# A change to a kernel

A Trainium2 kernel in raw Bass. Each change is traced through the code before it is run; then its result is given, and at the end why.

## The inputs

From the reference program:

~~~python
D_MODEL = 1024
BATCH = 1
SEQ = 1024
DEPTH = 2
DEC_BATCH = 1
DEC_SEQ = 32
PAST_LEN = 256
CHUNK = 64
Q_BLOCK = 128
N_A = (DEPTH + 1) // 2
N_B = DEPTH - N_A
PLE_DIM = 256
EPS = 1e-6
NEG = -1e30
H_A = 16
Q_RANK = 512
KV_RANK = 256
QK_NOPE = 64
QK_ROPE = 32
V_DIM = 64
ROPE_THETA = 10000.0
MLA_SCALE = (QK_NOPE + QK_ROPE) ** -0.5
H_B = 16
KV_H_B = 4
HD_B = 64
G_B = H_B // KV_H_B
FOX_SCALE = HD_B ** -0.5
FORGET_BIAS = 3.0
D_FF = ((8 * D_MODEL + 3 * 256 - 1) // (3 * 256)) * 256
kernel_name = "yoco_mla_fox_streaming_step"
_drawn_inputs = setup_inputs
def setup_inputs(seed: int = 0) -> dict:
    key = jax.random.key(seed)
    ks = iter(jax.random.split(key, 48))
    def nrm(shape, scale=1.0):
        return scale * jax.random.normal(next(ks), shape, jnp.float32)
    def gain(shape):
        return 1.0 + 0.05 * nrm(shape)
    d = D_MODEL
    return {
        "x_prompt": nrm((BATCH, SEQ, d)),
        "x_sample": nrm((DEC_BATCH, DEC_SEQ, d)),
        "p_prompt": nrm((DEPTH, BATCH, SEQ, PLE_DIM)),
        "p_sample": nrm((DEPTH, DEC_BATCH, DEC_SEQ, PLE_DIM)),
        "cache_ckv": nrm((N_A, DEC_BATCH, PAST_LEN, KV_RANK)),
        "cache_kr": nrm((N_A, DEC_BATCH, PAST_LEN, QK_ROPE)),
        "cache_k": nrm((DEC_BATCH, PAST_LEN, KV_H_B, HD_B)),
        "cache_v": nrm((DEC_BATCH, PAST_LEN, KV_H_B, HD_B)),
        "cache_logf": jax.nn.log_sigmoid(FORGET_BIAS + nrm((DEC_BATCH, PAST_LEN, H_B))),
        "w_dq": nrm((N_A, d, Q_RANK), d ** -0.5),
        "g_q": gain((N_A, Q_RANK)),
        "w_uq": nrm((N_A, Q_RANK, H_A * (QK_NOPE + QK_ROPE)), Q_RANK ** -0.5),
        "w_dkv": nrm((N_A, d, KV_RANK + QK_ROPE), d ** -0.5),
        "g_kv": gain((N_A, KV_RANK)),
        "w_uk": nrm((N_A, KV_RANK, H_A, QK_NOPE), KV_RANK ** -0.5),
        "w_uv": nrm((N_A, KV_RANK, H_A, V_DIM), KV_RANK ** -0.5),
        "w_oa": nrm((N_A, H_A * V_DIM, d), (H_A * V_DIM) ** -0.5),
        "g_shared": gain((d,)),
        "w_kb": nrm((d, KV_H_B * HD_B), d ** -0.5),
        "w_vb": nrm((d, KV_H_B * HD_B), d ** -0.5),
        "w_f": nrm((d, H_B), d ** -0.5),
        "b_f": FORGET_BIAS + 0.5 * nrm((H_B,)),
        "w_qb": nrm((N_B, d, H_B * HD_B), d ** -0.5),
        "w_ob": nrm((N_B, H_B * HD_B, d), (H_B * HD_B) ** -0.5),
        "g_mix_pre": gain((DEPTH, d)),
        "g_mix_post": gain((DEPTH, d)),
        "g_ffn_pre": gain((DEPTH, d)),
        "g_ffn_post": gain((DEPTH, d)),
        "w_gate": nrm((DEPTH, d, D_FF), d ** -0.5),
        "w_up": nrm((DEPTH, d, D_FF), d ** -0.5),
        "w_down": nrm((DEPTH, D_FF, d), D_FF ** -0.5),
        "w_ple": nrm((DEPTH, PLE_DIM, d), PLE_DIM ** -0.5),
        "g_ple_gate": gain((DEPTH, d)),
        "w_ple_gate": nrm((DEPTH, d, d), d ** -0.5),
        "g_ple_post": gain((DEPTH, d)),
    }
def setup_inputs(seed=0):
    import zlib
    import numpy as np
    out = dict(_drawn_inputs(seed))
    spreads = {}
    factors = {'g_ple_gate': 4.271}
    for name, (base, spread) in spreads.items():
        noise = np.random.default_rng([zlib.crc32(name.encode()), seed]).standard_normal(out[name].shape)
        drawn = base * np.exp(spread * noise) if base else spread * noise
        out[name] = __import__('jax').numpy.asarray(drawn.astype(out[name].dtype))
    for name, factor in factors.items():
        out[name] = (out[name] * factor).astype(out[name].dtype)
    return out
~~~

## The kernel

This version passes the check below. Parts that the changes do not touch are left out, as marked.

~~~python
from contextlib import ExitStack
import concourse.bass as bass
from concourse import mybir
F32 = mybir.dt.float32
F32R = mybir.dt.float32r
ACT = mybir.ActivationFunctionType
ALU = mybir.AluOpType
AX = mybir.AxisListType
P = 128
D = 1024
KD = D // P
SEQ, DEC, PAST = 1024, 32, 256
T = SEQ + DEC
TK = T + PAST
NB = 3
TB = T // NB
KB = 4
TKB = TK // KB
KT = (TK + P - 1) // P
H = 16
Q_RANK, KV_RANK, NOPE, ROPE, VD = 512, 256, 64, 32, 64
KVH, HD = 4, 64
# ... lines 23 to 28 left out
UW = 1024
# ... lines 30 to 43 left out
    at = SLOTS.get(name) or SLOTS.get(name[:2])
    return at[u] if at else u % 2
def unit_places():
    first, used, gained, uses = {}, {}, {}, {}
    at, use, gain = 0, [0, 0, 0], [0, 0, 0]
    for name, n, g in LIN:
        first[name], used[name], gained[name] = at, list(use), list(gain)
# ... lines 51 to 63 left out
for _n, _c in GROUPS:
# ... lines 65 to 67 left out
SB, NS = TB // 4, 4
# ... lines 69 to 96 left out
for _s in ("s2", "s3", "s4", "s5", "s6", "s7"):
    SQUARES += [((_s, "post", b), m) for m, b in PLACES] if _s in LIN_OUT else in_turn(_s, "post")
    if _s in ALTERNATE:
# ... lines 100 to 102 left out
SQ_AT = {x: n + 1 for n, x in enumerate(SQUARES)}
# ... lines 104 to 113 left out
        ADD_AT[_x] = (_e, 1 + sum(v[0] == _e for v in ADD_AT.values()))
        RINGS[ring_of(_x[0])].append(_x)
RING_AT = {x: n for r in RINGS.values() for n, x in enumerate(r)}
ORDER = [7, 6, 0, 1, 5, 4, 2, 8, 3]
STEPS = len(ORDER)
PAIR = 2 * STEPS
# ... lines 120 to 131 stand in the diff
OUT_PARTS = sorted([(4, 5, 6, 7), (8,), (0, 1, 2, 3)], key=lambda _t: max(ORDER.index(_i) for _i in _t))
OUT_AFTER = {max(_t, key=ORDER.index): _p for _p, _t in enumerate(OUT_PARTS)}
PART_OF = {_i: _p for _p, _t in enumerate(OUT_PARTS) for _i in _t}
def score_banks(s):
    i = ORDER[s % STEPS]
    return range(S_BANK[i], S_BANK[i] + (KEYS[i] + 511) // 512)
def banks_before(s):
    return next(t for t in range(s - 1, s - STEPS - 1, -1) if set(score_banks(t)) & set(score_banks(s)))
def part_needed(tile, hp):
    if tile != min(OUT_PARTS[PART_OF[tile]], key=ORDER.index):
        return None
# ... lines 143 to 154 stand in the diff
    return p % TURN_SLOTS if p < whole else p - 2 * HC + TURN_SLOTS
def slot_before(c):
    return next(b for b in range(c - 1, c - 2 * HC - 1, -1) if turn_slot(b) == turn_slot(c))
D_AT = [16 + (9 * d) // 2 for d in range(24)]
D_AT1 = [40 + 4 * d for d in range(24)]
D_AT2 = [8 + (7 * d) // 2 for d in range(24)]
# ... lines 161 to 166 left out
def group_at(name, u, b):
    if name in ("dkv", "kr"):
# ... lines 169 to 181 left out
def build_program(nc, io):
    with ExitStack() as ctx:
        base = (nc.sbuf_base + 31) // 32 * 32
        end = nc.sbuf_usable_end
        def at(name, shape, dt, offset):
            n = 4
            for x in shape[1:]:
                n *= x
            n = (n + 31) // 32 * 32
            assert base + offset + n <= end, (name, base + offset + n - end)
            return nc.alloc_sbuf_tensor_at(name, shape, dt, offset=base + offset), offset + n
        res, o = at("residual", [P, KD, T], F32, 0)
        n_off = o
        nh, o = at("act_hi", [P, KD, T], F32R, o)
        nl, o = at("act_lo", [P, KD, T], F32R, o)
        up_h, up_l = n_off + 4 * T * 4, n_off + KD * T * 4 + 4 * T * 4
        stgh, _ = at("stage_hi", [P, 2, TK], F32R, up_h)
        stgl, _ = at("stage_lo", [P, 2, TK], F32R, up_l)
        stvh, _ = at("stage_v_hi", [P, 2, 2, TK // 2], F32R, up_h)
        stvl, _ = at("stage_v_lo", [P, 2, 2, TK // 2], F32R, up_l)
# ... lines 202 to 241 left out
        sp, o = at("post_sums", [P, NB, TB], F32, ffn_end)
# ... lines 243 to 258 left out
        assert o <= ffn_end + rows4 + 8 * TB
        mraw, _ = at("mask_raw", [P, 2 * P], F32, yo + rows4)
        cc, _ = at("cached_latent", [P, 2, PAST], F32, yo + 2 * rows4)
        krf, o = at("rope_key", [P, TK], F32, yo + 6 * rows4)
        krt, o = at("rope_table_k", [P, T], F32, yo + 7 * rows4)
        fz, o = at("forget_z", [H, T], F32, yo + 2 * rows4)
        fe, o = at("forget_e", [H, T], F32, o)
        fu, o = at("forget_u", [H, T], F32, o)
        fl, o = at("forget_l", [H, T], F32, o)
        flog, o = at("forget_log", [H, TK], F32, o)
        assert o <= scr
        fcl, o = at("forget_cum_lo", [H, TK], F32R, yo + 2 * rows4)
# ... lines 271 to 281 stand in the diff
        pr, o = at("probs", [P, sum(KEYS)], F32, o)
# ... lines 283 to 288 stand in the diff
        ptl, o = at("probs_t_lo", [P, TURN_SLOTS, 4, P], F32R, attn_off + 4 * 4 * UW)
        assert o <= yo
        ps = ctx.enter_context(nc.psum_tensor("ps", [P, 8, 512], F32))
        def sem(name):
            return ctx.enter_context(nc.semaphore(name))
        const_in = sem("const_in")
# ... lines 295 to 329 left out
        g_sc, g_sig = sem("gate_scaled"), sem("gate_sigmoid")
        fx_a, fx_v = sem("forget_act"), sem("forget_dve")
        at_qk = [sem("at_qk0"), sem("at_qk1")]
        at_v = [sem("at_v0"), sem("at_v1")]
        bias_one = sem("bias_rows_one")
        cache_out = sem("cache_out")
# ... lines 336 to 341 stand in the diff
        def v_slot(g):
            return (g + 2) % 4
        def v_stage(buf, g, rows):
            return buf[0:rows, v_slot(g) // 2, v_slot(g) % 2, 0:512]
        def v_uses(slot, g):
            return sum(v_slot(x) == slot for x in range(g))
# ... lines 348 to 361 left out
        def root_cols(k):
            return ps[0:SB, 6, NS * (k % 2):NS * (k % 2) + NS]
        def spread_to(kind):
            return ps[:, 6, 64:64 + TB] if kind == "pre" else ps[:, 7, 0:TB]
# ... lines 366 to 368 left out
        def bank(g):
            return (g - GROUP0["pg0"] if g >= GROUP0["pg0"] else g) % LBANKS
        halves_of = {n: (io[n + "_hi"], io[n + "_lo"]) for n in ("kA", "vA", "qA", "kB", "vB", "qB", "kr", "nck")}
        def qk_ready(layer, uses):
            return 16 * (uses * QK_DMAS[layer] + KR_DMAS + layer * (H // 2) * QK_DMAS[0])
# ... lines 374 to 399 stand in the diff
            def load_unit(name, slot, use, unit):
                if not (isinstance(use, int) and use == 0):
                    sp.wait_ge(w_rdy[slot], use)
                sp.dma_start(wraw[:, slot, :], io["units"][unit]).then_inc(w_raw[slot], 16)
            def lin_load(name, j):
                slot, use, _ = USES[name, j]
                load_unit(name, slot, use, UNIT0[name] + j)
            sp.dma_start(gains[:], io["gains"]).then_inc(const_in, 16)
            sp.dma_start(ident[:], io["ident"]).then_inc(const_in, 16)
            for b in range(NB):
                sp.dma_start(res[:, :, cols_of(b)], io["xT"][:, :, cols_of(b)]).then_inc(x_in[b], 16)
                if b == 0:
                    for j in range(2):
                        lin_load("dkv", j)
                    lin_load("kr", 0)
            sp.dma_start(mraw[:], io["masks"]).then_inc(mask_in, 16)
            sp.dma_start(krt[0:2 * ROPE, :], io["krt"]).then_inc(tab_in, 16)
            sp.dma_start(cc[:], io["cckvT"]).then_inc(cache_in, 16)
            sp.dma_start(krf[64:64 + ROPE, T:TK], io["ckrT"]).then_inc(ckr_in, 16)
# ... lines 419 to 421 left out
            sp.dma_start(io["kr_out"], krf[64:64 + ROPE, 0:T]).then_inc(kr_out, 16)
            for j in range(2):
                lin_load("uk", j)
            sp.wait_ge(n_t, T_AT[NORM_AT["s1", "kv", 2] + 1])
            sp.dma_start(io["ckv_out"], y[:, 4:6, :]).then_inc(ckv_out, 16)
# ... lines 427 to 429 left out
            sp.dma_start(cs[:], io["cs"]).then_inc(tab_in, 16)
            def store(slot, dsts, waits):
                for s, v in waits:
                    sp.wait_ge(s, v)
                for dst, src in dsts:
                    sp.dma_start(dst, src.bitcast(F32)).then_inc(st_out[slot], 16)
            def both(name, at, slot, rows, cols):
                hi, lo = halves_of[name]
# ... lines 438 to 442 left out
            for dst, src in zip(halves_of["kr"], (krh, krl)):
                sp.dma_start(dst, src[64:64 + ROPE, :].bitcast(F32)).then_inc(kr_sc, 16)
            lin_load("uq", 0)
            lin_load("uq", 1)
            for g in range(2 * KT):
                half, kt = g // KT, g % KT
                rows = min(P, TK - kt * P)
                sp.wait_ge(lin_ev, GROUP0["uv"] + g + 1)
                for t, buf in zip(halves_of["vA"], (stvh, stvl)):
                    sp.dma_start(t[kt * P:kt * P + rows, half * 512:(half + 1) * 512],
                                 v_stage(buf, g, rows).bitcast(F32)).then_inc(sv_out[v_slot(g)], 16)
# ... lines 454 to 458 left out
            def key_rope(b):
                for tiles, src in zip((kh, kl), halves_of["kr"]):
                    for r in range(2):
                        rows = slice(NOPE + r * ROPE, NOPE + (r + 1) * ROPE)
                        sp.dma_start(tiles[b][rows, :].bitcast(F32), src).then_inc(at_qk[b], 16)
            def qk_load(layer, b, h, kv):
                if layer == 0:
                    parts = [(qh[b][:], halves_of["qA"][0][h]), (ql[b][:], halves_of["qA"][1][h]),
                             (kh[b][0:NOPE, :], io["kA_hi_h"][h]), (kl[b][0:NOPE, :], io["kA_lo_h"][h])]
                else:
                    q_hi, q_lo, k_hi, k_lo = io["qB_hi_h"][h], io["qB_lo_h"][h], io["kB_hi_h"][kv], io["kB_lo_h"][kv]
                    parts = [(qh[b][0:HD, :], q_hi), (qh[b][HD:P, :], q_lo), (ql[b][0:HD, :], q_hi),
                             (kh[b][0:HD, :], k_hi), (kh[b][HD:P, :], k_hi), (kl[b][0:HD, :], k_lo),
                             (kl[b][HD:HD + 1, :], io["nck_hi_h"][h]), (kl[b][HD + 1:HD + 2, :], io["nck_lo_h"][h])]
                assert len(parts) == QK_DMAS[layer]
                for dst, src in parts:
# ... lines 475 to 483 stand in the diff
                    qk_load(layer, b, i * 2 + b, kv)
                    sp.wait_ge(at_pv, i * (2 * HC) + (layer * H * HC + (b - 1) * HC))
                    v_load(layer, b, kv if layer else i * 2 + b)
                if layer:
                    qk_load(1, 1, 1, 0)
# ... lines 489 to 493 left out
                else:
                    for b in range(2):
                        again(1, b, 0)
                    with sp.Fori(1, KVH) as kv:
                        for half in range(2):
                            for b in range(2):
                                again(kv * 2 + half, b, kv)
# ... lines 501 to 508 left out
            for s in range(4):
                sp.wait_ge(sv_out[s], 32 * v_uses(s, 2 * KT))
# ... lines 511 to 523 left out
            def tail_loads(layer):
                name = ("oa", "ob")[layer]
                sp.wait_ge(at_pv, (layer + 1) * H * HC)
                sp.dma_start(praw[:], io["pT"][layer]).then_inc(p_in, 16)
# ... lines 528 to 531 left out
                for h, tile in enumerate((ph, praw)):
                    sp.wait_ge((p_hi, p_lo)[h], layer + 1)
                    for b in range(NB):
                        src = tile[:, :, cols_of(b)]
                        sp.dma_start(io["p_parts"][layer, b, :, h], src.bitcast(F32) if h == 0 else src).then_inc(p_st, 16)
                if layer == 0:
                    sp.wait_ge(w_rdy[2], USED["cache"][2] + 1)
                    for tiles, part in ((wh, "hi"), (wl, "lo")):
                        for m in range(2):
                            sp.dma_start(io[f"kB_{part}"][m * P:(m + 1) * P, T:TK],
                                         tiles[:, 2, m * PAST:(m + 1) * PAST].bitcast(F32)).then_inc(cache_out, 16)
                            sp.dma_start(io[f"vB_{part}"][T + m * P:T + (m + 1) * P, :],
                                         tiles[:, 2, (m + 2) * PAST:(m + 3) * PAST].bitcast(F32)).then_inc(cache_out, 16)
# ... lines 545 to 617 left out
        def _(pool):
# ... lines 619 to 773 left out
        def _(pe):
            def three(out, ah, al, bh, bl, first, last):
                nc.tensor.matmul(out, ah, bh, start=first, stop=False)
                nc.tensor.matmul(out, ah, bl, start=False, stop=False)
                return nc.tensor.matmul(out, al, bh, start=False, stop=last)
# ... lines 779 to 783 left out
            def cols(key):
# ... lines 785 to 790 left out
                for s in range(NS):
                    mm = nc.tensor.matmul(root_cols(k)[:, s:s + 1], sum_tile(key)[:, s * SB:(s + 1) * SB], ones[:, 0:1],
                                          start=True, stop=True)
                mm.then_inc(n_col, 1)
            def spread(key):
# ... lines 796 to 803 left out
                mm = nc.tensor.matmul(spread_to(kind), ones[0:SB, :], diag[0:SB].rearrange("p s t -> p (s t)"),
                                      start=True, stop=True)
                mm.then_inc(n_bc, 1)
            def group(g, slot, xh, xl, c, w=TB, K=KD, m=0, M=P, key=None, among=()):
                bank_free(g)
                out = ps[0:M, bank(g), 0:w]
                for k in range(K):
# ... lines 811 to 816 left out
                    mm = three(out, ah, al, xh[:, k, c:c + w], xl[:, k, c:c + w], k == 0, k == K - 1)
                mm.then_inc(lin_rd, 1)
            def place(name, u, b, M=P, key=None, among=()):
                slot, use, _ = USES[name, u]
# ... lines 821 to 842 left out
            for u in range(2):
                slot, use, _ = USES["uk", u]
# ... lines 845 to 851 left out
            for half in range(2):
                pe.wait_ge(w_rdy[half], USED["uv"][half] + 1)
                for kt in range(KT):
# ... lines 855 to 857 left out
                    for k in range(2):
                        c = slice(kt * P, kt * P + rows)
                        bh, bl = wcols(half, k * 512, 512)
                        mm = three(ps[0:rows, bank(g), :], cvh[:, k, c], cvl[:, k, c], bh, bl, k == 0, k == 1)
                    mm.then_inc(lin_rd, 1)
            pe.wait_ge(n_done, HI_AT[NORM_AT["s1", "q", 2] + 1])
            with pe.Fori(0, 4) as i:
                for s in range(2):
                    pe.wait_ge(w_rdy[s], i + (USED["uq"][s] + 1))
                    for m in range(2):
                        for b in range(NB):
                            n = GROUP0["uq"] + (s * 2 + m) * NB + b
                            pe.wait_ge(lin_ev, i * 12 + (n - (LBANKS - 1)))
                            for k in range(4):
                                ah, al = wcols(s, (m * 4 + k) * P, P)
                                mm = three(ps[:, bank(n), 0:TB], ah, al, nh[:, k, cols_of(b)], nl[:, k, cols_of(b)],
                                           k == 0, k == 3)
                            mm.then_inc(lin_rd, 1)
            def attn_pe(layer):
                base_n = layer * H * STEPS
                pe.wait_ge(lin_ev, GROUP0[("oa", "ob")[layer]])
                def scores(pair_no, s, first):
                    hp, i = s // STEPS, ORDER[s % STEPS]
                    if s % STEPS == 0:
                        pe.wait_ge(at_qk[hp], pair_no * (16 * QK_DMAS[layer]) + qk_ready(layer, 1))
                        if first and layer:
                            pe.wait_ge(bias_one, 1)
                    if not (first and banks_before(s) < 0):
                        pe.wait_ge(at_e, pair_no * PAIR + (base_n + banks_before(s) + 1))
                    qc = slice(i * P, i * P + (P if i < 8 else DEC))
                    M = P if i < 8 else DEC
                    k0, k1 = (0, (i + 1) * P) if i < 8 else (SEQ, TK)
                    buf = S_BANK[i]
# ... lines 891 to 893 left out
                    while c < k1:
                        w = min(512, k1 - c)
                        out = ps[0:M, buf + nb, 0:w]
                        dg = masked and (c + w == k1 if i < 8 else c == k0)
                        if layer == 0:
                            mm = three(out, qh[hp][:, qc], ql[hp][:, qc], kh[hp][:, c:c + w], kl[hp][:, c:c + w],
                                       True, not dg)
                        else:
                            nc.tensor.matmul(out, qh[hp][:, qc], kh[hp][:, c:c + w], start=True, stop=False)
                            mm = nc.tensor.matmul(out, ql[hp][0:HD + 2, qc], kl[hp][0:HD + 2, c:c + w], start=False,
                                                  stop=not dg)
                        if dg:
                            dc = w - P if i < 8 else 0
                            mm = nc.tensor.matmul(ps[0:M, buf + nb, dc:dc + M], ident_r[0:M, 0:M],
                                                  mask_r[0:M, layer, 0:M], start=False, stop=True)
                        c += w
                        nb += 1
# ... lines 911 to 963 stand in the diff
                            turn(i, c, first)
                            if (c >= PV_LAG or not first) and not sample:
                                pv(i, c - PV_LAG, first)
                    if drain:
                        for c in range(-PV_LAG, 0):
# ... lines 969 to 974 left out
            def ple_group(layer, b, m):
                n = 24 * layer + b * KD + m
                slot, use, _ = USES[f"pe{layer}", m // 4]
# ... lines 978 to 984 left out
                for k in range(2):
                    ah, al = wcols(slot, ((m % 4) * 2 + k) * P, P)
                    mm = three(ps[:, 3 + n % 3, 0:TB], ah, al, pb[:, b, 0, k, :], pb[:, b, 1, k, :], k == 0, k == 1)
                mm.then_inc(pe_rd, 1)
            def ffn_pe(layer):
# ... lines 990 to 995 left out
                def down(f, par, d, last=False):
# ... lines 997 to 1005 left out
                    mm = three(ps[:, d % 2 if last else 6 + d % 2, 0:TB], wh[:, 2, m * P:(m + 1) * P],
                               wl[:, 2, m * P:(m + 1) * P], hh[par][:, b * TB:(b + 1) * TB], hl[par][:, b * TB:(b + 1) * TB],
                               True, True)
                    mm.then_inc(fd_rd, 1)
                def products(f, slot, b, n0, among=lambda n: None, key=None, first=False):
                    rd, freed = ((fg_rd, f_sg), (fu_rd, f_u))[slot]
                    if not (first and layer == 0):
                        pe.wait_ge(freed, f * 3 + (3 * f0 + b - 2))
                    for k in range(KD):
                        if key is not None:
                            pe.wait_ge(*lo_ready(key, k))
                        xh, xl = nh[:, k, b * TB:(b + 1) * TB], nl[:, k, b * TB:(b + 1) * TB]
                        ah, al = wcols(slot, k * P, P)
                        for pas, (a, x) in enumerate(((ah, xh), (ah, xl), (al, xh))):
                            mm = nc.tensor.matmul(ps[:, 3 * slot + b, 0:TB], a, x, start=(k == 0 and pas == 0),
                                                  stop=(k == KD - 1 and pas == 2))
                            if k == KD - 1 and pas == 2:
                                mm.then_inc(rd, 1)
                            among(n0 + 3 * k + pas + 1)
# ... lines 1025 to 1061 left out
                def last_tile():
                    f, par = NF - 1, (NF - 1) % 2
                    def among(n):
                        if n in D_AT2:
                            down(f - 1, 1 - par, D_AT2.index(n))
                        if n in E_AT2:
                            down(f, par, E_AT2.index(n), True)
                    for n, (slot, b) in enumerate(LAST_ORDER):
                        pe.wait_ge(w_rdy[slot], f + (u[slot] + 1))
                        products(f, slot, b, 24 * n, among)
                    key = f"s{3 + 3 * layer}"
                    for d in range(KD, 3 * KD):
                        down(f, par, d, True)
                        if d == KD + 4:
                            cols((key, "post", 0))
                        elif d == 2 * KD - 1:
                            spread((key, "post", 0))
                        elif d == 2 * KD + 6:
                            cols((key, "post", 1))
                        if d in (2 * KD + 2, 2 * KD + 4, 2 * KD + 6):
                            ple(0, (d - 2 * KD - 2) // 2)
                    spread((key, "post", 1))
# ... lines 1084 to 1159 left out
            with pe.Fori(0, 4) as i:
                for s in range(2):
                    pe.wait_ge(w_rdy[s], i + (USED["qb"][s] + 1))
                    for b in range(NB):
                        n = GROUP0["qb"] + s * NB + b
                        pe.wait_ge(lin_ev, i * 6 + (n - (LBANKS - 1)))
                        for k in range(KD):
                            ah, al = wcols(s, k * P, P)
                            mm = three(ps[:, bank(n), 0:TB], ah, al, nh[:, k, cols_of(b)], nl[:, k, cols_of(b)],
# ... lines 1169 to 1175 left out
        def _(act):
# ... lines 1177 to 1259 left out
            def hi_of(n, rd, out, src, **kw):
                act.wait_ge(*rd)
                nc.scalar.activation(out, src, ACT.Copy, **kw).then_inc(sp_hi, 1)
# ... lines 1263 to 1291 left out
            for s in range(2):
                act.wait_ge(sv_out[s], 32 * v_uses(s, 2 * KT))
            with act.Fori(0, 4) as i:
                for h in range(4):
                    if h == 1:
                        for s in range(2, 4):
                            act.wait_ge(sv_out[s], 32 * v_uses(s, 2 * KT))
# ... lines 1299 to 1303 left out
            def attn_act(layer):
                base_n, base_c = layer * H * STEPS, layer * H * HC
                def stored():
                    for n in range(2):
                        act.wait_ge(st_out[n], 32 * (4 + 8) + layer * (48 * (1 + 5 - n) + 32 * 4))
                def exps(i, s, first):
                    tile = ORDER[s % STEPS]
                    if first and layer and tile == 0 and s < STEPS:
                        stored()
                    M = P if tile < 8 else DEC
# ... lines 1314 to 1320 stand in the diff
                    act.wait_ge(at_t, i * (2 * HC) + (base_c + c + 1))
                    if not (first and slot_before(c) < 0):
                        act.wait_ge(at_pv, i * (2 * HC) + (base_c + slot_before(c) + 1))
                    for dst, src in turned(c, pth):
                        last = nc.scalar.activation(dst, src, ACT.Copy)
                    last.then_inc(at_hi, 1)
                def outs(i, c):
                    if is_out(c):
                        dst, src, _ = out_part(c, i, nh)
                        act.wait_ge(at_pv, i * (2 * HC) + (base_c + c + 1))
                        nc.scalar.activation(dst, src, ACT.Copy).then_inc(at_ohi, 1)
                def pair(i, first, drain=False):
                    for s in range(T_LAG if drain else PAIR):
# ... lines 1334 to 1346 stand in the diff
                pair(0, True)
                with act.Fori(1, H // 2) as i:
                    pair(i, False)
                pair(H // 2, False, True)
            attn_act(0)
            def split_high(slot, use, free):
# ... lines 1353 to 1355 left out
            def ffn_act(layer):
                f0 = layer * NF
                s, sf = f"s{2 + 3 * layer}", f"s{3 + 3 * layer}"
                def silu(f, b, first=False):
# ... lines 1360 to 1362 left out
                    nc.scalar.activation(sg[:, b, :], ps[:, b, 0:TB], ACT.Silu).then_inc(f_sg, 1)
# ... lines 1364 to 1623 left out
        def _(dve):
            V = nc.vector
# ... lines 1626 to 1650 left out
            def low(key, j0=0, j1=None):
                s, kind, b = key
                c = cols_of(b)
                for j in range(j0, TILES[kind] if j1 is None else j1):
                    dve.wait_ge(n_hi, HI_AT[NORM_AT[key]] + j + 1)
                    hi, lo, raw = {"kv": (cvh, cvl, y[:, 4 + j, c] if kind == "kv" else None),
# ... lines 1657 to 1670 left out
            kv, q = [[("s1", kind, b) for b in range(NB)] for kind in ("kv", "q")]
# ... lines 1672 to 1736 left out
            for m in range(8):
                for b in range(KB):
# ... lines 1739 to 1757 left out
                    elif n == 14:
                        dve.wait_ge(kr_hi, 1)
                        V.tensor_tensor(krl[64:64 + ROPE, :], krf[64:64 + ROPE, :], krh[64:64 + ROPE, :].bitcast(F32),
                                        ALU.subtract).then_inc(kr_lo, 1)
# ... lines 1762 to 1773 left out
            def q_lo(i, n, done):
                h, c = n // NB, slice(n % NB * TB, (n % NB + 1) * TB)
                dve.wait_ge(sp_hi, i * 12 + done + n + 1)
                V.tensor_tensor(stgl[:, h % 2, c], qf[:, n % 2, :], stgh[:, h % 2, c].bitcast(F32),
                                ALU.subtract).then_inc(q_done, 1)
# ... lines 1779 to 1788 left out
            def attention(layer):
                base_n, base_c = layer * H * STEPS, layer * H * HC
                def neg_max(i, s):
                    k, tile = s % STEPS, ORDER[s % STEPS]
                    M = P if tile < 8 else DEC
                    dve.wait_ge(at_s, i * PAIR + (base_n + s + 1))
                    V.tensor_reduce(nmx[0:M, k:k + 1], score_tile(tile), AX.X, ALU.max, negate=True).then_inc(at_nm, 1)
                def invert(i, s, first):
                    k, tile = s % STEPS, ORDER[s % STEPS]
                    M = P if tile < 8 else DEC
                    dve.wait_ge(at_e, i * PAIR + (base_n + s + 1))
                    if not (first and s < STEPS):
                        dve.wait_ge(at_p, i * PAIR + (base_n + s - STEPS + 1))
                    V.reciprocal(rinv[0:M, k:k + 1], rsum[0:M, k:k + 1]).then_inc(at_r, 1)
                def lo(i, c):
                    dve.wait_ge(at_hi, i * (2 * HC) + (base_c + c + 1))
                    for (dst, src), (hi, _) in zip(turned(c, ptl), turned(c, pth)):
                        last = V.tensor_tensor(dst, src, hi.bitcast(F32), ALU.subtract)
                    last.then_inc(at_lo, 1)
                def outs(i, c):
# ... lines 1809 to 1815 stand in the diff
                            neg_max(i, s)
# ... lines 1817 to 1823 stand in the diff
                                outs(i, c - OUT_LAG)
                    if drain:
                        for c in range(-OUT_LAG, 0):
                            outs(i, c)
                pair(0, True)
# ... lines 1829 to 1831 left out
            def ffn(layer):
                f0 = layer * NF
                s, sf = f"s{2 + 3 * layer}", f"s{3 + 3 * layer}"
                def regular(at):
                    return sorted([(p, "down", d) for d, p in enumerate(at)]
                                  + [(24 * (b + 1), "gate", b) for b in range(NB)]
                                  + [(72 + 24 * (b + 1), "mul", b) for b in range(NB)]
                                  + [(108 + 21 * b, "lo", b) for b in range(NB)])
                def down(f, d, first=False, last=False):
                    m, b = d % KD, d // KD
                    c = slice(b * TB, (b + 1) * TB)
                    src = ps[:, d % 2 if last else 6 + d % 2, 0:TB]
                    dve.wait_ge(fd_rd, f * 24 + (24 * f0 + d + 1))
                    if first:
                        V.tensor_copy(y[:, m, c], src).then_inc(f_acc, 1)
                    else:
                        V.tensor_tensor(y[:, m, c], src, y[:, m, c], ALU.add).then_inc(f_acc, 1)
                def gate(f, b):
                    dve.wait_ge(fg_rd, f * 3 + (3 * f0 + b + 1))
                    V.tensor_tensor(ps[:, b, 0:TB], ps[:, b, 0:TB], rsp[:, cols_of(b)], ALU.mult).then_inc(f_g, 1)
# ... lines 1852 to 1858 left out
                def lo(f, par, b):
                    c = cols_of(b)
                    dve.wait_ge(f_hi, f * 3 + (3 * f0 + b + 1))
                    V.tensor_tensor(hl[par][:, c], sg[:, b, :], hh[par][:, c].bitcast(F32), ALU.subtract).then_inc(f_lo, 1)
                def ple_low(j):
                    slot, use, _ = USES[f"pe{layer}", j]
                    dve.wait_ge(w_hi[slot], use + 1)
                    V.tensor_tensor(wl[:, slot, :], wraw[:, slot, :], wh[:, slot, :].bitcast(F32),
                                    ALU.subtract).then_inc(w_rdy[slot], 1)
# ... lines 1868 to 2147 left out
    def cols(m, width=P):
# ... lines 2149 to 2161 left out
    kr = w["w_dkv"][0][:, KV_RANK:]
# ... lines 2163 to 2187 left out
    for name, n, _ in LIN:
# ... lines 2189 to 2202 left out
    cols = {"mix_pre0": eight(w["g_mix_pre"][0], every), "q": eight(w["g_q"][0], [0, 1, 2, 3] * 2),
            "mix_post0": eight(w["g_mix_post"][0], every), "ffn_pre0": eight(w["g_ffn_pre"][0], every),
            "ffn_post0": eight(w["g_ffn_post"][0], every), "ple_gate0": eight(w["g_ple_gate"][0], every),
            "ple_post0": eight(w["g_ple_post"][0], every), "shared": eight(w["g_shared"], every),
            "shared_v": eight(w["g_shared"], [0, 0, 1, 1, 2, 2, 3, 3]),
            "shared_v2": eight(w["g_shared"], [4, 4, 5, 5, 6, 6, 7, 7]),
# ... lines 2209 to 2214 left out
    half = ROPE // 2
# ... lines 2216 to 2246 left out
    io = {n: nc.dram_tensor(n, a.shape, F32, kind="ExternalInput").ap() for n, a in arrays.items()}
    def dram(name, shape, kind="Internal"):
        io[name] = nc.dram_tensor(name, shape, F32, kind=kind).ap()
# ... lines 2250 to 2256 left out
    for part in ("hi", "lo"):
# ... lines 2258 to 2285 left out
~~~

## The check

Each version is built for the chip and then run in the instruction-level simulator with its race detector on. The run must end, and the outputs must be finite and agree with the reference within bounds. A version can fail by a data race, a semaphore race, a deadlock, NaN or inf, wrong values, a read of memory that it has not written, or a refusal by the build. The simulator fills memory that was never written with NaN and refuses most reads of bytes that still belong to an earlier tile.

## Change 1, to the kernel above

~~~diff
--- before.py
+++ after.py
@@ -120,12 +120,19 @@
 T_LAG = 4
 TURN_SLOTS = 4
 PV_LAG, OUT_LAG = 2, 2
+RUNS = [(6, 7), (0, 1), (4, 5), (8,), (2, 3)]
+RUN_STEPS = [5, 5, 6, 6, 7, 8, 9, 10, 11, 12, 12]
+def blocks_of(run):
+    if run == (8,):
+        return [(k, 8) for k in range(3)]
+    a, b = run
+    return [(k, t) for k in range(b) for t in (a, b)] + [(b, b)]
 CHUNKS = []
-for _s in range(PAIR):
-    _i = ORDER[_s % STEPS]
-    _n = 3 if _i == 8 else _i + 1
-    CHUNKS += [(_s, _i, _k, min(4, _n - _k)) for _k in range(0, _n, 4)]
-HC = len(CHUNKS) // 2
+for _run in RUNS:
+    _all = blocks_of(_run)
+    CHUNKS += [(_run, _all[_k:_k + 4], _k == 0, _k + 4 >= len(_all)) for _k in range(0, len(_all), 4)]
+HC = len(CHUNKS)
+assert HC == len(RUN_STEPS)
 KEYS = [(_i + 1) * P for _i in range(8)] + [DEC + PAST]
 S_BANK = {7: 0, 6: 2, 0: 0, 1: 1, 5: 2, 4: 0, 2: 2, 8: 3, 3: 2}
 PROB_AT = {_i: sum(KEYS[:_i]) for _i in range(9)}
@@ -143,12 +150,14 @@
     return (3 * hp + PART_OF[4] + 1 if tile == 8
             else 3 * (hp - 1) + (PART_OF[8] if tile > 3 else PART_OF[0]) + 1)
 def chunk(c):
-    s, i, k0, n = CHUNKS[c % (2 * HC)]
-    last = k0 + n == (3 if i == 8 else i + 1)
-    return s + c // (2 * HC) * PAIR, i, k0, n, last
-def chunks_of(s):
-    at = s // PAIR * 2 * HC
-    return [at + c for c, x in enumerate(CHUNKS) if x[0] == s % PAIR]
+    return CHUNKS[c % HC]
+def step_of(c):
+    return max(ORDER.index(t) for t in chunk(c)[0]) + c // HC * STEPS
+def chunks_at(s):
+    return [h * HC + k for h in (-1, 0, 1) for k, x in enumerate(RUN_STEPS) if h * STEPS + x == s]
+def last_turn(s):
+    tile = ORDER[s % STEPS]
+    return s // STEPS * HC + max(k for k, x in enumerate(CHUNKS) if tile in x[0])
 def turn_slot(c):
     p = c % (2 * HC)
     whole = 2 * HC // TURN_SLOTS * TURN_SLOTS
@@ -271,11 +280,11 @@
         fcum, o = at("forget_cum", [H, TK], F32, o)
         fch, o = at("forget_cum_hi", [H, TK], F32R, o)
         assert o <= yo + 6 * rows4
-        qh, ql, kh, kl, vh, vl = [], [], [], [], [], []
+        qh, ql, kh, kl, vv = [], [], [], [], []
         o = yo
         for b in range(2):
             for tiles, name, shape in ((qh, "q_hi", [P, T]), (ql, "q_lo", [P, T]), (kh, "k_hi", [P, TK]),
-                                       (kl, "k_lo", [P, TK]), (vh, "v_hi", [P, KT, VD]), (vl, "v_lo", [P, KT, VD])):
+                                       (kl, "k_lo", [P, TK]), (vv, "v_both", [P, KT, 2, VD])):
                 tile, o = at(f"{name}{b}", shape, F32R, o)
                 tiles.append(tile)
             assert b or o <= scr
@@ -283,6 +292,7 @@
         nmx, o = at("neg_max", [P, STEPS], F32, o)
         rsum, o = at("row_sum", [P, STEPS], F32, o)
         rinv, o = at("row_inv", [P, STEPS], F32, o)
+        osum, o = at("out_partial", [P, 512], F32, o)
         assert o <= top
         pth, o = at("probs_t_hi", [P, TURN_SLOTS, 4, P], F32R, attn_off + 4 * UW)
         assert o == attn_off + 3 * 4 * UW
@@ -336,6 +346,7 @@
         at_s, at_t, at_pv = sem("at_scores"), sem("at_turned"), sem("at_pv")
         at_nm, at_r, at_p, at_lo, at_olo = (sem("at_negmax"), sem("at_rinv"), sem("at_probs"),
                                             sem("at_pt_lo"), sem("at_o_lo"))
+        at_oadd = sem("at_o_lo_added")
         at_e, at_hi, at_ohi = sem("at_exp"), sem("at_pt_hi"), sem("at_o_hi")
         def cols_of(b):
             return slice(b * TB, (b + 1) * TB)
@@ -374,26 +385,30 @@
         def v_ready(layer, uses):
             return 16 * V_DMAS * (uses + layer * (H // 2))
         def turned(c, buf):
-            _, i, _, n, _ = chunk(c)
+            run, of, _, _ = chunk(c)
+            n = len(of)
             v = ps[:, 4 + c % 2, :].rearrange("p (t q) -> p t q", q=P)
-            if i < 8:
+            if run != (8,):
                 return [(buf[:, turn_slot(c), 0:n, :], v[:, 0:n, :])]
             return [(buf[:, turn_slot(c), 0:2, 0:DEC], v[:, 0:2, 0:DEC]),
                     (buf[0:DEC, turn_slot(c), 2, 0:DEC], v[0:DEC, 2, 0:DEC])]
-        def out_part(c, i, buf):
-            _, tile, _, _, last = chunk(c)
+        def last_tile(c):
+            return max(chunk(c)[0], key=ORDER.index)
+        def out_part(c, i, buf, half=0):
+            tile = last_tile(c)
             hp = c // HC
             rows = slice(64 * (hp % 2), 64 * (hp % 2) + 64)
             pair = i + (-1 if c < 0 else 0)
             part = OUT_AFTER[tile]
-            cols, src = ((slice(SEQ, T), ps[0:VD, 7, 0:DEC]) if tile == 8 else
-                         (slice(512, SEQ), ps[0:VD, 7, :]) if tile > 3 else (slice(0, 512), ps[0:VD, 6, :]))
+            of = slice(half * VD, (half + 1) * VD)
+            cols, src = ((slice(SEQ, T), ps[of, 7, 0:DEC]) if tile == 8 else
+                         (slice(512, SEQ), ps[of, 7, :]) if tile > 3 else (slice(0, 512), ps[of, 6, :]))
             return buf[rows, pair, cols], src, 3 * hp + part + 1
         def score_tile(tile):
             M = P if tile < 8 else DEC
             return ps[0:M, 0:4, :].rearrange("p a b -> p (a b)")[:, 512 * S_BANK[tile]:512 * S_BANK[tile] + KEYS[tile]]
         def is_out(c):
-            return chunk(c)[4] and chunk(c)[1] in OUT_AFTER
+            return chunk(c)[3] and last_tile(c) in OUT_AFTER
         block = ctx.enter_context(nc.Block())
         @block.sync
         def _(sp):
@@ -475,9 +490,9 @@
                     sp.dma_start(dst.bitcast(F32), src).then_inc(at_qk[b], 16)
             def v_load(layer, b, kv):
                 n = "AB"[layer]
-                for tiles, part in ((vh, "hi"), (vl, "lo")):
-                    sp.dma_start(tiles[b][:, 0:KT - 1, :].bitcast(F32), io[f"v{n}_{part}_full"][kv]).then_inc(at_v[b], 16)
-                    sp.dma_start(tiles[b][0:TK % P, KT - 1, :].bitcast(F32), io[f"v{n}_{part}_last"][kv]).then_inc(at_v[b], 16)
+                for x, part in enumerate(("hi", "lo")):
+                    sp.dma_start(vv[b][:, 0:KT - 1, x, :].bitcast(F32), io[f"v{n}_{part}_full"][kv]).then_inc(at_v[b], 16)
+                    sp.dma_start(vv[b][0:TK % P, KT - 1, x, :].bitcast(F32), io[f"v{n}_{part}_last"][kv]).then_inc(at_v[b], 16)
             def attn_loads(layer):
                 def again(i, b, kv):
                     sp.wait_ge(at_s, i * PAIR + (layer * H * STEPS + (b - 1) * STEPS))
@@ -911,53 +926,56 @@
                     mm.then_inc(at_s, 1)
                 base_c = layer * H * HC
                 def turn_waits(i, c, first):
-                    s, _, k0, _, _ = chunk(c)
-                    if k0 == 0:
-                        pe.wait_ge(at_p, i * PAIR + (base_n + s + 1))
+                    if chunk(c)[2]:
+                        pe.wait_ge(at_p, i * PAIR + (base_n + step_of(c) + 1))
                     if not (first and c < 2):
                         pe.wait_ge(at_lo, i * (2 * HC) + (base_c + c - 1))
                 def turn(i, c, first):
-                    s, tile, k0, n, _ = chunk(c)
-                    M = P if tile < 8 else DEC
-                    if tile < 8:
+                    run, of, _, _ = chunk(c)
+                    M = P if run != (8,) else DEC
+                    if run != (8,):
                         turn_waits(i, c, first)
-                    for j in range(n):
-                        kt = k0 + j
+                    for j, (kt, tile) in enumerate(of):
                         kr = P if (tile < 8 or kt < 2) else DEC
                         mm = nc.tensor.transpose(ps[0:kr, 4 + c % 2, j * P:j * P + M],
                                                  pr[0:M, PROB_AT[tile] + kt * P:PROB_AT[tile] + kt * P + kr],
                                                  ident[0:M, 0:M])
                     mm.then_inc(at_t, 1)
                 def pv(i, c, first):
-                    _, tile, k0, n, last = chunk(c)
+                    run, of, begins, ends = chunk(c)
                     hp = c // HC
-                    if k0 == 0:
-                        need = part_needed(tile, hp)
+                    if begins:
+                        need = part_needed(min(run, key=ORDER.index), hp)
                         if need is not None and not (first and need <= 0):
                             pe.wait_ge(at_olo, i * 6 + (3 * layer * H + need))
                     if c % HC == 0 and not (first and c == 0):
                         pe.wait_ge(at_v[hp % 2], (i + (-1 if c < 0 else 0)) * (16 * V_DMAS) + v_ready(layer, 1))
                     pe.wait_ge(at_lo, i * (2 * HC) + (base_c + c + 1))
-                    M = P if tile < 8 else DEC
-                    if tile < 8:
-                        out = ps[0:VD, 6 + tile // 4, (tile % 4) * P:(tile % 4 + 1) * P]
+                    def products(kt, j, n, tile, kr, M):
+                        halves = vv[hp % 2][0:kr, kt if tile < 8 else 8 + kt, :, :].rearrange("p x d -> p (x d)")
+                        q0 = tile % 4 * P if tile < 8 else 0
+                        out = ps[:, 6 + tile // 4 if tile < 8 else 7, q0:q0 + (n - 1) * P + M]
+                        for h, buf in enumerate((pth, ptl)):
+                            p = buf[0:kr, turn_slot(c), j:j + n, 0:M]
+                            mm = nc.tensor.matmul(out, halves, p.rearrange("p t q -> p (t q)") if n > 1 else p[:, 0, :],
+                                                  start=kt == 0 and h == 0, stop=ends and j + n == len(of) and h == 1)
+                        return mm
+                    if run == (8,):
+                        for j, (kt, tile) in enumerate(of):
+                            mm = products(kt, j, 1, tile, P if kt < 2 else DEC, DEC)
                     else:
-                        out = ps[0:VD, 7, 0:DEC]
-                    for j in range(n):
-                        kt = k0 + j
-                        kr = P if (tile < 8 or kt < 2) else DEC
-                        vt = kt if tile < 8 else 8 + kt
-                        mm = three(out, vh[hp % 2][0:kr, vt, :], vl[hp % 2][0:kr, vt, :], pth[0:kr, turn_slot(c), j, 0:M],
-                                   ptl[0:kr, turn_slot(c), j, 0:M], kt == 0, last and j == n - 1)
+                        for j in range(0, len(of), 2):
+                            kt, tile = of[j]
+                            mm = products(kt, j, min(2, len(of) - j), tile, P, P)
                     mm.then_inc(at_pv, 1)
                 def pair(i, first, drain=False):
                     for s in range(T_LAG if drain else PAIR):
                         if not drain:
                             scores(i, s, first)
-                        for c in chunks_of(s - T_LAG):
+                        for c in chunks_at(s):
                             if c < 0 and first:
                                 continue
-                            sample = chunk(c)[1] == 8
+                            sample = chunk(c)[0] == (8,)
                             if sample:
                                 turn_waits(i, c, first)
                                 pv(i, c - PV_LAG, first)
@@ -1314,7 +1332,7 @@
                     k = s % STEPS
                     act.wait_ge(at_nm, i * PAIR + (base_n + s + 1))
                     if not (first and s < STEPS):
-                        act.wait_ge(at_t, i * (2 * HC) + (base_c + chunks_of(s - STEPS)[-1] + 1))
+                        act.wait_ge(at_t, i * (2 * HC) + (base_c + last_turn(s - STEPS) + 1))
                     nc.scalar.activation(pr[0:M, PROB_AT[tile]:PROB_AT[tile] + KEYS[tile]], score_tile(tile), ACT.Exp,
                                          bias=nmx[0:M, k:k + 1], accum_out=rsum[0:M, k:k + 1]).then_inc(at_e, 1)
                 def hi(i, c, first):
@@ -1334,13 +1352,15 @@
                         todo = [] if drain else [s]
                         if first and not layer and s == STEPS - 1:
                             stored()
-                        for c in chunks_of(s - T_LAG):
+                        for c in chunks_at(s):
                             if c >= 0 or not first:
                                 hi(i, c, first)
                             if c >= OUT_LAG or not first:
                                 outs(i, c - OUT_LAG)
                             while todo:
                                 exps(i, todo.pop(), first)
+                        while todo:
+                            exps(i, todo.pop(), first)
                     if drain:
                         for c in range(-OUT_LAG, 0):
                             outs(i, c)
@@ -1809,7 +1829,14 @@
                     if is_out(c):
                         dst, src, n = out_part(c, i, nl)
                         dve.wait_ge(at_ohi, i * 6 + (3 * layer * H + n))
-                        V.tensor_tensor(dst, src, out_part(c, i, nh)[0].bitcast(F32), ALU.subtract).then_inc(at_olo, 1)
+                        hp, src_cols = c // HC, src.shape[-1]
+                        part = osum[64 * (hp % 2):64 * (hp % 2) + VD, 0:src_cols]
+                        _, src_lo, _ = out_part(c, i, nl, 1)
+                        if not (isinstance(i, int) and i == 0 and n == 1):
+                            dve.wait_ge(at_olo, i * 6 + (3 * layer * H + n - 1))
+                        V.tensor_tensor(part, src_lo, out_part(c, i, nh)[0].bitcast(F32), ALU.subtract).then_inc(at_oadd, 1)
+                        dve.wait_ge(at_oadd, i * 6 + (3 * layer * H + n))
+                        V.tensor_tensor(dst, src, part, ALU.add).then_inc(at_olo, 1)
                 def pair(i, first, drain=False):
                     for s in range(T_LAG if drain else PAIR):
                         if not drain:
@@ -1817,7 +1844,7 @@
                         todo = [s - 1] if (s >= 1 or not first) and not (drain and s > 0) else []
                         while todo:
                             invert(i, todo.pop(), first)
-                        for c in chunks_of(s - T_LAG):
+                        for c in chunks_at(s):
                             if c >= 0 or not first:
                                 lo(i, c)
                             if c >= OUT_LAG or not first:
~~~

### Trace

**Step 1, the hunks in order.**
- `RUNS`, `RUN_STEPS`, `CHUNKS`: query tiles are joined in pairs, and `HC` changes.
- `chunk`, `step_of`, `chunks_at`, `last_turn`: new index functions.
- `vh`, `vl` become `vv` [P, KT, 2, VD]. `osum` [P, 512] is added before `assert o <= top`.
- The semaphore `at_oadd` is new.
- `turned`, `last_tile`, `out_part(half)`, `score_tile`, `is_out`: chunk shapes, and PSUM rows 64:128 of banks 6 and 7.
- `v_load`: DMA destinations inside `vv`.
- PE `turn_waits`, `turn`, `pv`: banks 4 to 7, waits on `at_p`, `at_lo`, `at_olo`, `at_v`.
- ACT `exps`: its wait on `at_t`. ACT `pair`: a second `while todo`.
- DVE `outs`: two operations instead of one. DVE `pair`: `chunks_at`.

**Step 2, the chunk list.** The blocks number 15, 3, 11, 3 and 7, which make 4+1+3+1+2 = 11 chunks. `RUN_STEPS` has 11 entries, so the assert holds. Chunks 0-3 are (6,7), 4 is (0,1), 5-7 are (4,5), 8 is the sample and 9-10 are (2,3). Does `range(b)` overrun the smaller tile? With b = a+1 it ends at k = a, and (b, b) follows. The set is exact.

**Step 3, is each chunk scheduled once and in order?** `h = 0` gives steps 5,5,6,6,7,8,9,10,11,12,12. `h = 1` gives 14,14,15,15,16,17 for c = 11..16. `h = -1` gives c = -5 at s=0, -4 at 1, -3 at 2, and -2 and -1 at 3, which are 17..21 of the preceding pair. All 22 appear, ascending. The drain covers s = 0..3, so the last pair's five leftovers run too.

**Step 4, are the probabilities ready before a turn?** `step_of` is 1, 3, 5, 7 and 8 for the runs. Run (4,5) turns at s=8 and needs `at_p` 6. DVE issues `invert(5)` at s=6, after `exps(5)` at s=5. The Pool lines that raise `at_p` are left out. For c=-3, `step_of` is 7-9 = -2, step 16 of the previous pair: correct. The count also covers the earlier tile of the run if Pool normalises in step order, as the count's use by step implies.

**Step 5, can `exps` overwrite probabilities not yet turned?** s=9 waits for chunk 3, s=11 for 4, s=13 for 7, s=15 and s=17 for 10, s=16 for 8. Chunk 10 turns at s=12, before s=15. At s=6 with i≥1, `last_turn(-3)` = -1, turned at s=3. Each wait names the last chunk containing that tile, and none points forward.

**Step 6, a cycle through ACT?** At s=4 and s=13 there are no chunks, and the new `while todo` still runs `exps`. `scores(10)` needs exp 8; ACT runs `hi(5)` then `exps(8)` at s=8, and PE issues `turn(5)` in that same step. `scores(1)` of a later pair needs exp 17, issued after `hi(16)`, whose turn is also in s=17. No backward edge appears.

**Step 7, turn slots.** 2*HC = 22 and `whole` = 20, so p=20 takes slot 2 and p=21 slot 3. `slot_before(20)` = 18, `slot_before(21)` = 19. `hi(20)` needs pv(18), which PE issues right after `turn(20)`, and pv(18) needs only lo(18). For c=0 the predecessor is -6; for c=2 it is -2, issued with c=0. Banks 4 and 5 alternate since 22 is even, and `at_lo >= c-1` covers chunk c-2.

**Step 8, the products.** Chunk 0: j=0 takes kt=0, tiles 6 and 7, out bank 7 columns 256:512; j=2 takes kt=1. Chunk 3: j=0 is kt=6 with two tiles, j=2 is kt=7 with tile 7 alone, columns 384:512. Chunk 4 is kt=0 on bank 6 columns 0:256, then kt=1 on 128:256. Stationary is [kr,128], moving is at most [kr,256], output is 128 rows in one bank. Rows 0:64 get V_hi times both halves of P, rows 64:128 V_lo times both. V_lo times P_lo is merely an extra small term.

**Step 9, written-bits.** `start` occurs once per run, at kt=0, covering both tiles. Does a start wipe a live sum? Run (4,5) starts in bank 7 only after run (6,7) is complete, and the Trainium skill's PSUM page says a start clears the bits and leaves other data. Tile 6's columns end without `stop`; the same page says that flag has no observable effect on hardware.

**Step 10, overwriting outputs.** The sample writes bank 7 columns 0:32, over tile 4. `part_needed(8, hp)` gives 3*hp+1, so pv(8) waits for part 0 to be read. PE at s=12: turn(9), pv(7), turn(10), pv(8). ACT: hi(9), outs(7). DVE: lo(9), outs(7). No cycle. Run (6,7) of the next head waits 3*(hp-1)+2, run (0,1) waits 3*(hp-1)+3. `at_olo` rises after both DVE reads, so rows 64:128 and the bank-collision rule are covered as well.

**Step 11, output parts.** `last_tile` is 4 for (4,5), 8, and 3 for (2,3), so outputs follow chunks 7, 8 and 10. Run (6,7) gives 6, not in `OUT_AFTER`. Row halves and negative pair indices agree.

**Step 12, DVE arithmetic and order.** part = lo - hi, then dst = src + part, so hi + dst = src + lo. Each operation has one PSUM input. The read of `part` waits `at_oadd` n. Reuse of `osum` waits `at_olo` n-1. The one skip is i=0, n=1; in layer 1 the older `osum` read is behind the layer's projection, whose input is that output. For c=-4, n = -2: consistent with the previous pair's 4.

**Step 13, value loads.** KT=11; `vv` slices [128,10,64] and [32,64] match the former tiles. Four DMAs still serve each head. Sample block kt=2 uses index 10 and 32 rows, all written. The `at_pv` waits scale with `HC`: loading b=1 waits i*22, pv(21), issued at s=5 of pair i, and it is needed at s=15.

**Step 14, space and operands.** `vv` takes 5632 bytes, equal to both old tiles. `osum` adds 2048 bytes. The definition of `top` is left out, so the total cannot be formed; this remains a residual risk. The rearranges merge adjacent contiguous dims. Start partitions are 0 or 64, legal quadrants.

**Step 15, weighing.** No printed fault stands. The riskiest new access is DVE's write of `osum` and read of PSUM rows 64:128, closed by `dve.wait_ge(at_oadd, ...)`, the `at_olo` wait before it and PE's `part_needed` wait. The forecast is a pass, with the unseen `top` as the chief doubt.

Verdict before the run: it passes the check (chance of passing: 80 in 100).

### Result

The version passed the check. It also gave the right result on a Trainium2 chip.

## Why change 1 passed

A near version failed with a data race:

~~~text
RaceCondition: Single-core race (core 0)
WRITE(out_partial_121) without proper synchronization with prior op READ(out_partial_121) which is DVE instruction #857, but this WRITE is only synchronized with DVE instructions through #856.
Prior Instruction I-16310 : DVE TensorTensor wait:S[at_o_lo_added]>=47 out=[dt.float32r@act_lo_51_set+549088:[[8448, 64], [1, 32]]] in=[dt.float32@ps_set+3584:[[4096, 64], [1, 32]], dt.float32@out_partial_121_set+32768:[[512, 64], [1, 32]]] op=AluOpType.add  update:S[at_o_lo]++1
[cut]
~~~

From that version to this one:

~~~diff
--- before.py
+++ after.py
@@ -1833,4 +1833,6 @@
                         part = osum[64 * (hp % 2):64 * (hp % 2) + VD, 0:src_cols]
                         _, src_lo, _ = out_part(c, i, nl, 1)
+                        if not (isinstance(i, int) and i == 0 and n == 1):
+                            dve.wait_ge(at_olo, i * 6 + (3 * layer * H + n - 1))
                         V.tensor_tensor(part, src_lo, out_part(c, i, nh)[0].bitcast(F32), ALU.subtract).then_inc(at_oadd, 1)
                         dve.wait_ge(at_oadd, i * 6 + (3 * layer * H + n))
~~~

The change splits each output part on DVE in two: a subtract writes `part`, a slice of the single buffer `osum`, and an add reads it. The buffer is reused for every part, so the next subtract must not overwrite it while the previous add still reads. The line that ensures this is `dve.wait_ge(at_olo, i * 6 + (3 * layer * H + n - 1))`, since the add ends with `.then_inc(at_olo, 1)`.

The near version lacks exactly that line and its guard. Its message names the prior reader, an add that waited for `at_o_lo_added` >= 47 and reads `out_partial` from partition 64, 32 columns wide. That is head 15's sample part: 42 + 5 = 47. The racing write is likely the subtract of part 48, same partitions, 512 columns. DVE was synchronized through #856, likely the subtract whose `at_oadd` increment #857 waited for, but not with #857 itself.

The rule comes from the message: program order on DVE does not order a write after an earlier read. The skill's VectorE page says only that the drain does not make a same-engine read-after-write safe, which is what `dve.wait_ge(at_oadd, ...)` handles. Whether the missing wait would harm a chip is not run.

The PSUM side holds through `part_needed` and `at_olo`, which rises only after both reads.

The trace in hindsight. The forecast was right. Step 12 decided it: it named the reuse of `osum` and the `at_olo` wait for n-1, the line absent from the near version. Recounted: 15, 3, 11, 3 and 7 blocks give 11 chunks; slots 2 and 3 for p=20 and 21 follow 18 and 19; c=-4 gives n=-2, the previous pair's 4; pv(21) is issued at s=5.

Step 4 rested on left-out Pool lines for `at_p`. Step 12's account of the skipped wait in layer 1 rested on left-out projection lines, and step 14 left `top` unsummed. The pass settles that the space fits and that the simulator finds no race at the skip; the right result on the chip supports the value path.

To carry over. When one vector operation is split into two through a single reused scratch buffer, check both waits on the same engine: the read after the write, and the next write after the previous read. An increment by the writer covers only the first.
